# Slot sharing and a new issue order for weight loads, weight sums and operand splits in the down projection

A Trainium2 kernel in Tile, reviewed for correctness before it was run.

## The reference

~~~python
import jax, jax.numpy as jnp
from jax import lax
import numpy as np
D_MODEL = 1024
BATCH = 1
SEQ = 1024
DEPTH = 1
EPS = 1e-6
POOL_WINDOWS = (2, 4, 8, 16)
N_POOL_GROUPS = len(POOL_WINDOWS)
POOL_WIDTH = D_MODEL // 2
POOL_GC = POOL_WIDTH // N_POOL_GROUPS
HEAD_DIM = 64
N_Q_HEADS = (D_MODEL // 2) // HEAD_DIM
N_KV_HEADS = 2
GROUP = N_Q_HEADS // N_KV_HEADS
ATTN_WIDTH = N_Q_HEADS * HEAD_DIM
KV_WIDTH = N_KV_HEADS * HEAD_DIM
WINDOW = 128
BLOCK = 128
NEG_INF = -1e30
ROPE_THETA = 500000.0
ROT_DIM = HEAD_DIM // 4
N_BRANCHES = 2
GATE_WIDTH = N_BRANCHES * D_MODEL
IN_SPLITS = (POOL_WIDTH, POOL_WIDTH + ATTN_WIDTH, POOL_WIDTH + ATTN_WIDTH + KV_WIDTH,
             POOL_WIDTH + ATTN_WIDTH + 2 * KV_WIDTH)
IN_WIDTH = POOL_WIDTH + ATTN_WIDTH + 2 * KV_WIDTH + GATE_WIDTH
D_FF = 4 * D_MODEL
kernel_name = "hybrid_pool_swa_sink_gated_block"
def _rmsnorm(x, g):
    xf = x.astype(jnp.float32)
    r = lax.rsqrt(jnp.mean(xf * xf, axis=-1, keepdims=True) + EPS)
    return (xf * r * g.astype(jnp.float32)).astype(x.dtype)
def _partial_rotary(t, cos, sin):
    half = ROT_DIM // 2
    t1 = t[..., :half]
    t2 = t[..., half:ROT_DIM]
    c = cos[None, :, None, :].astype(t.dtype)
    s = sin[None, :, None, :].astype(t.dtype)
    return jnp.concatenate([t1 * c - t2 * s, t2 * c + t1 * s, t[..., ROT_DIM:]], axis=-1)
def _multiscale_pool(u, w_pool, pool_scale):
    B, S, _ = u.shape
    uf = u.astype(jnp.float32)
    cs = jnp.pad(jnp.cumsum(uf, axis=1), ((0, 0), (1, 0), (0, 0)))
    t = jnp.arange(S)
    pooled = []
    for gi, w in enumerate(POOL_WINDOWS):
        c = cs[..., gi * POOL_GC:(gi + 1) * POOL_GC]
        upper = c[:, 1:]
        lower = jnp.pad(c[:, :S + 1 - w], ((0, 0), (w - 1, 0), (0, 0)))
        count = jnp.minimum(t + 1, w).astype(jnp.float32)[None, :, None]
        pooled.append((upper - lower) / count)
    pooled = jnp.stack(pooled, axis=2)
    diff = (pooled - uf.reshape(B, S, N_POOL_GROUPS, POOL_GC)).astype(u.dtype)
    mixed = jnp.einsum('bsgc,gcd->bsgd', diff, w_pool)
    return mixed.reshape(B, S, POOL_WIDTH) * pool_scale
def _sliding_window_sink_attention(q, k, v, sinks):
    B, S = q.shape[0], q.shape[1]
    nb = S // BLOCK
    qb = q.reshape(B, nb, BLOCK, N_KV_HEADS, GROUP, HEAD_DIM)
    def with_prev(t):
        tb = t.reshape(B, nb, BLOCK, N_KV_HEADS, HEAD_DIM)
        prev = jnp.pad(tb[:, :-1], ((0, 0), (1, 0), (0, 0), (0, 0), (0, 0)))
        return jnp.concatenate([prev, tb], axis=2)
    kk = with_prev(k)
    vv = with_prev(v)
    scale = HEAD_DIM ** -0.5
    s = jnp.einsum('bnqhgd,bnkhd->bnhgqk', qb, kk).astype(jnp.float32) * scale
    qi = jnp.arange(BLOCK)[:, None]
    kj = jnp.arange(2 * BLOCK)[None, :]
    rel = qi + BLOCK - kj
    band = (rel >= 0) & (rel < WINDOW)
    has_prev = (jnp.arange(nb) > 0)[:, None, None] | (kj >= BLOCK)[None]
    valid = band[None] & has_prev
    s = jnp.where(valid[None, :, None, None], s, NEG_INF)
    sink = jnp.broadcast_to(sinks.astype(jnp.float32).reshape(1, 1, N_KV_HEADS, GROUP, 1, 1),
                            s.shape[:-1] + (1,))
    p = jax.nn.softmax(jnp.concatenate([s, sink], axis=-1), axis=-1)[..., :-1]
    o = jnp.einsum('bnhgqk,bnkhd->bnqhgd', p.astype(v.dtype), vv)
    return o.reshape(B, S, ATTN_WIDTH)
def setup_inputs(seed: int = 0) -> dict:
    key = jax.random.key(seed)
    ks = jax.random.split(key, 16)
    nrm = jax.random.normal
    f32 = jnp.float32
    def gain(k):
        return 1.0 + 0.1 * nrm(k, (DEPTH, D_MODEL), f32)
    return {
        "x": nrm(ks[0], (BATCH, SEQ, D_MODEL), f32),
        "g_mix_pre": gain(ks[1]),
        "w_in": nrm(ks[2], (DEPTH, D_MODEL, IN_WIDTH), f32) * D_MODEL ** -0.5,
        "b_in": 0.02 * nrm(ks[3], (DEPTH, IN_WIDTH), f32),
        "w_pool": nrm(ks[4], (DEPTH, N_POOL_GROUPS, POOL_GC, POOL_GC), f32) * POOL_GC ** -0.5,
        "pool_scale": 1.0 + 0.1 * nrm(ks[5], (DEPTH, POOL_WIDTH), f32),
        "attn_sinks": 0.5 * nrm(ks[6], (DEPTH, N_Q_HEADS), f32),
        "w_branch_pool": nrm(ks[7], (DEPTH, POOL_WIDTH, D_MODEL), f32) * POOL_WIDTH ** -0.5,
        "w_branch_attn": nrm(ks[8], (DEPTH, ATTN_WIDTH, D_MODEL), f32) * ATTN_WIDTH ** -0.5,
        "w_out": nrm(ks[9], (DEPTH, D_MODEL, D_MODEL), f32) * D_MODEL ** -0.5,
        "g_mix_post": gain(ks[10]),
        "g_mlp_pre": gain(ks[11]),
        "w_up": nrm(ks[12], (DEPTH, D_MODEL, D_FF), f32) * D_MODEL ** -0.5,
        "w_down": nrm(ks[13], (DEPTH, D_FF, D_MODEL), f32) * D_FF ** -0.5,
        "g_mlp_post": gain(ks[14]),
    }
def reference(x, g_mix_pre, w_in, b_in, w_pool, pool_scale, attn_sinks, w_branch_pool,
              w_branch_attn, w_out, g_mix_post, g_mlp_pre, w_up, w_down, g_mlp_post):
    B, S, _ = x.shape
    pos = jnp.arange(S, dtype=jnp.float32)
    inv_freq = ROPE_THETA ** (-jnp.arange(0, ROT_DIM, 2, dtype=jnp.float32) / ROT_DIM)
    ang = pos[:, None] * inv_freq[None, :]
    cos, sin = jnp.cos(ang), jnp.sin(ang)
    for l in range(DEPTH):
        h = _rmsnorm(x, g_mix_pre[l])
        proj = jnp.einsum('bsd,de->bse', h, w_in[l]) + b_in[l]
        u_pool, q, k, v, gates = jnp.split(proj, IN_SPLITS, axis=-1)
        y_pool = _multiscale_pool(u_pool, w_pool[l], pool_scale[l])
        q = _partial_rotary(q.reshape(B, S, N_Q_HEADS, HEAD_DIM), cos, sin)
        k = _partial_rotary(k.reshape(B, S, N_KV_HEADS, HEAD_DIM), cos, sin)
        v = v.reshape(B, S, N_KV_HEADS, HEAD_DIM)
        y_attn = _sliding_window_sink_attention(
            q.reshape(B, S, N_KV_HEADS, GROUP, HEAD_DIM), k, v, attn_sinks[l])
        g = jax.nn.sigmoid(gates.astype(jnp.float32)).astype(x.dtype)
        g_pool, g_attn = g[..., :D_MODEL], g[..., D_MODEL:]
        merged = (g_pool * jnp.einsum('bsc,cd->bsd', y_pool, w_branch_pool[l])
                  + g_attn * jnp.einsum('bsc,cd->bsd', y_attn, w_branch_attn[l]))
        mix = jnp.einsum('bsd,de->bse', merged, w_out[l])
        x = x + _rmsnorm(mix, g_mix_post[l])
        h2 = _rmsnorm(x, g_mlp_pre[l])
        ff = jnp.einsum('bsf,fd->bsd',
                        jnp.square(jax.nn.relu(jnp.einsum('bsd,df->bsf', h2, w_up[l]))), w_down[l])
        x = x + _rmsnorm(ff, g_mlp_post[l])
    return x
_drawn_inputs = setup_inputs
def setup_inputs(seed=0):
    import zlib
    import numpy as np
    out = dict(_drawn_inputs(seed))
    spreads = {}
    factors = {'b_in': 3.3, 'attn_sinks': 8.0}
    for name, (base, spread) in spreads.items():
        noise = np.random.default_rng([zlib.crc32(name.encode()), seed]).standard_normal(out[name].shape)
        drawn = base * np.exp(spread * noise) if base else spread * noise
        out[name] = __import__('jax').numpy.asarray(drawn.astype(out[name].dtype))
    for name, factor in factors.items():
        out[name] = (out[name] * factor).astype(out[name].dtype)
    return out
~~~

## The kernel before

This version passed the check below.

Parts that the change does not touch are left out, as marked.

~~~python
import numpy as np
from contextlib import ExitStack, nullcontext
import concourse.bass as bass
import concourse.tile as tile
from concourse import mybir
from concourse._compat import with_exitstack
F32 = mybir.dt.float32
F32R = mybir.dt.float32r
AF = mybir.ActivationFunctionType
ALU = mybir.AluOpType
AX = mybir.AxisListType
P = 128
S = 1024
D = 1024
NT = S // P
NK = D // P
EPS = 1e-6
NEG = -1e30
WINDOWS = (2, 4, 8, 16)
NH = 8
HD = 64
ROT = 16
THETA = 500000.0
F = 4096
NF = F // P
HEAD_ORDER = (0, 4, 1, 5, 2, 6, 3, 7)
PASSES = ((0, 0), (0, 1), (1, 0))
C_ID = 0
C_MASK = C_ID + P
C_COS = C_MASK + 2 * P
C_SIN = C_COS + NT * 8
C_CNT = C_SIN + NT * 8
C_N = C_CNT + 16
V_G = 0
V_BU = V_G + 8
V_BG = V_BU + 4
V_PS = V_BG + 16
V_ONE = V_PS + 4
V_N = V_ONE + 1
@with_exitstack
def block_kernel(ctx: ExitStack, tc, xt, x, consts, vecs, sinks, b_qkv, g_post, g_mlp, g_mlp_post,
# ... lines 42 to 44 left out
    cp = ctx.enter_context(tc.tile_pool(name="cp", bufs=1))
    bcp = ctx.enter_context(tc.tile_pool(name="bcp", bufs=2))
    st = ctx.enter_context(tc.tile_pool(name="st", bufs=3))
    wp = ctx.enter_context(tc.tile_pool(name="wp", bufs=6))
    sp = ctx.enter_context(tc.tile_pool(name="sp", bufs=3))
    psa_pool = tc.tile_pool(name="psa", bufs=1, space=bass.MemoryType.PSUM)
# ... lines 51 to 56 left out
    def stage(shape):
        return st.tile([P] + shape, F32, tag="st", name=nm("st"))
    def wslot(shape):
        return wp.tile([P] + shape, F32R, tag="wh", name=nm("wh"))
    yp_pool = tc.tile_pool(name="yy", bufs=4, side="right")
    yy = yp_pool.__enter__()
    ga_ = ctx.enter_context(tc.tile_pool(name="ga", bufs=6))
    ap_pool = tc.tile_pool(name="ap", bufs=1)
    ap_ = ap_pool.__enter__()
    def at(tag, bufs, shape, dt=F32):
        return ap_.tile([P] + shape, dt, tag=tag, name=nm(tag), bufs=bufs)
    def bank(tag, shape=None):
        return psum["pool"].tile([P] + (shape or [512]), F32, tag=tag, name=nm(tag), bufs=psum["bufs"][tag])
    def small(n=8, tag="sm"):
        return sp.tile([P, n], F32, tag=tag, name=nm(tag))
    def flat(t):
        return t.rearrange("p a b -> p (a b)")
    def f32(ap):
        return ap.bitcast(F32)
    def split(hi, lo, src, eng=dve, first=None):
        if first is None:
            act.copy(hi, src)
        else:
            first.tensor_copy(hi, src)
        return eng.tensor_tensor(lo, src, f32(hi), ALU.subtract)
    def rsqrt(out_r, sums, n):
        s = small()
        act.activation(s[:, :n], sums, AF.Sqrt, scale=1.0 / D, bias=eps)
        ms = small()
        dve.tensor_scalar(ms[:, :n], sums, 1.0 / D, EPS, ALU.mult, ALU.add)
        r = small()
        dve.reciprocal(r[:, :n], s[:, :n])
# ... lines 89 to 96 left out
    ROOT_D = D ** -0.5
# ... lines 98 to 116 left out
    cst = cp.tile([P, C_N], F32, name="cst")
    vec = cp.tile([P, V_N], F32, name="vec")
    snk = cp.tile([P, NH], F32, name="snk")
    nsnk = cp.tile([P, NH], F32, name="nsnk")
    r1 = cp.tile([P, NT], F32, name="r1")
    eps = cp.tile([P, 1], F32, name="eps")
# ... lines 123 to 126 left out
    pad = sp.tile([P, 32], F32, name="pad", bufs=1)
# ... lines 128 to 130 left out
    ident = cst[:, C_ID:C_ID + P]
    from_prev = cst[:, C_MASK:C_MASK + P].bitcast(mybir.dt.uint32)
    own_t = cst[:, C_MASK + P:C_MASK + 2 * P]
    neg = pad[:, :1]
    def bcast(src, n):
        t = bcp.tile([P, 1024], F32, tag="bc", name=nm("bc"))
        nc.sync.dma_start(t[:, :n], src.unsqueeze(0).broadcast_to([P, n]))
        return t
    xpool = tc.tile_pool(name="xp", bufs=16, side="right", reuse_waits="tile")
# ... lines 140 to 159 left out
    def scaled(t, xs, gk, th, a, b):
        src = xs[:, th * 512 + a:th * 512 + b]
        act.activation(t[:, 0, a:b], src, AF.Identity, scale=gk)
        dve.scalar_tensor_tensor(t[:, 1, a:b], src, gk, f32(t[:, 0, a:b]), ALU.mult, ALU.subtract)
    later = []
    ssq = small()
    def square_row(n):
# ... lines 167 to 169 left out
    for k in range(NK):
        xs = at("s4", 4, [S])
        ws = stage([768]) if k else ws_first
        if k < 2:
# ... lines 174 to 179 left out
            else:
                nc.sync.dma_start(ws[:, 512:], w_qkv[k][:, 512:])
            later.append((k, xs))
        else:
            nc.sync.dma_start(xs, xt[k])
            nc.sync.dma_start(ws, w_qkv[k])
            if k == 2:
                for i, t in later:
                    nc.sync.dma_start(t[:, 512:], xt[i][:, 512:])
        halves_ = [xp.tile([P, 2, 512], F32R, tag="x", name=nm("x")) for _ in range(2)]
        gk = vec[:, V_G + k:V_G + k + 1]
        q = wslot([2, 512]) if k < 6 else ga_.tile([P, 2, 512], F32R, tag="ga", name=nm("wq"))
        if k % 2 == 0:
            wkv.append(ga_.tile([P, 2, 2, 256], F32R, tag="ga", name=nm("wkv")))
        kv = wkv[-1]
        first = k == 0
        if first:
            split(q[:, 0, :], q[:, 1, :], ws[:, :512], first=dve)
        for a, b in ((0, 256), (256, 512)) if first else ((0, 512),):
            scaled(halves_[0], xs, gk, 0, a, b)
        if not first:
            split(q[:, 0, :], q[:, 1, :], ws[:, :512])
        split(kv[:, 0, k % 2, :], kv[:, 1, k % 2, :], ws[:, 512:])
# ... lines 203 to 210 left out
        if k == 2:
            for i, t in later:
                scaled(xs_[i][1], t, vec[:, V_G + i:V_G + i + 1], 1, 0, 512)
        if k >= 5:
# ... lines 215 to 249 left out
    def tf_of(n):
        if n not in tfs:
            tfs[n] = flat(yy.tile([P, 2, 512], F32, tag="y", name=nm("tf"))) if n in (2, 3, 7) else at("qkv", 3, [1024])
# ... lines 253 to 257 left out
    def rotate(n):
# ... lines 259 to 264 left out
        b = sp.tile([P, 10, 2, 8], F32, tag="rb", name=nm("rb"), bufs=1)
# ... lines 266 to 297 left out
    SCALE = HD ** -0.5
# ... lines 299 to 324 left out
    def softmax_max(n):
        s8 = scores[n].rearrange("p a b k -> p (a b) k")
        nmx, es, den = (sp.tile([P, NH], F32, tag=t, name=nm(t)) for t in ("nmx", "es", "den"))
# ... lines 328 to 359 left out
    WINDOW = ((HD, 0), (3 * HD, 4 * HD))
    def attend_v(n):
        pt, pc = probs.pop(n)
        yt = yy.tile([P, 2, 512], F32, tag="y", name=nm("yt"))
# ... lines 364 to 366 left out
        for j, (kv, v, p, ph) in enumerate(mms):
            c = WINDOW[kv][ph]
            pe.matmul(yb[:, kv], v[:, c:c + P], p[ph][:, 4 * kv:4 * kv + 4].rearrange("p i q -> p (i q)"),
                      start=j < 2, stop=j >= len(mms) - 2)
        act.copy(flat(yt), flat(yb))
        for kv in range(2):
# ... lines 373 to 382 left out
    rb = bcp.tile([P, 1024], F32, tag="bc", name="rb_all")
# ... lines 384 to 402 left out
    OPERAND = {1: "B11", 2: "B21", 3: "B22", 4: "T4", 5: "T1", 6: "T2", 7: "T3"}
    class Pairs:
        def __init__(self, src, big, result, close_first, close0, close1, close_third):
# ... lines 406 to 409 left out
            self.X = {n: [None] * 4 for n in OPERAND.values()}
            self.raw, self.w, self.sums, self.f0, self.b1 = {}, {}, {}, {}, {}
        def load(self, f, t=None):
            t = stage([NK, P]) if t is None else t
            nc.sync.dma_start(t, self.src[f])
            self.raw[f] = t
        def operand(self, p, i):
            r0, r1_ = self.raw[2 * p], self.raw.get(2 * p + 1)
            if i in (5, 6, 3):
                if p not in self.sums:
                    self.sums[p] = ga_.tile([P, 2, 4, P], F32, tag="ga", name=nm("ws"))
                    dve.tensor_tensor(self.sums[p][:, 0], r1_[:, :4], r1_[:, 4:], ALU.add)
                src, s2 = self.sums[p][:, 0], self.sums[p][:, 1]
                if i == 6:
                    dve.tensor_tensor(s2, src, r0[:, :4], ALU.subtract)
                    src = s2
                elif i == 3:
                    src = r0[:, 4:]
                    dve.tensor_tensor(src, src, s2, ALU.subtract)
            elif i == 7:
                src = r0[:, :4]
                dve.tensor_tensor(src, r0[:, :4], r1_[:, :4], ALU.subtract)
# ... lines 432 to 440 left out
        def sums56(self, p):
            r0, r1_ = self.raw[2 * p], self.raw[2 * p + 1]
            t = self.sums[p] = ga_.tile([P, 2, 4, P], F32, tag="ga", name=nm("ws"))
            dve.tensor_tensor(t[:, 0], r1_[:, :4], r1_[:, 4:], ALU.add)
            dve.tensor_tensor(t[:, 1], t[:, 0], r0[:, :4], ALU.subtract)
        def sums37(self, p):
            r0, r1_ = self.raw[2 * p], self.raw[2 * p + 1]
            dve.tensor_tensor(r0[:, 4:], r0[:, 4:], self.sums[p][:, 1], ALU.subtract)
            dve.tensor_tensor(r0[:, :4], r0[:, :4], r1_[:, :4], ALU.subtract)
        def split56(self, p, tile_):
            self.both(p, 5, 6, self.sums.pop(p), tile_)
        def split37(self, p, tile_):
            self.both(p, 7, 3, self.raw[2 * p].rearrange("p (a k) n -> p a k n", a=2), tile_)
# ... lines 454 to 534 left out
    def ar(shape):
        return ga_.tile([P] + shape, F32R, tag="ga", name=nm("ar"))
    def half(p, i):
        if i == 1:
            gt.f0[p] = ga_.tile([P, S], F32, tag="ga", name=nm("f0"))
# ... lines 540 to 562 left out
    def wb_mm(gi):
        whi, wlo = wb[gi]
        t = ga_.tile([P, D], F32, tag="ga", name=nm("wt"))
# ... lines 566 to 579 left out
    def others():
# ... lines 581 to 600 left out
        gt.load(2 * spilled[1])
        steps = [(p, i) for p in spilled + (6, 7) for i in (1, 2)]
        for j, (p, i) in enumerate(steps[:16]):
            if j == 0:
                between[0].append(lambda: gt.operand(*steps[1]))
                between[0].append(lambda: gt.operand(*steps[2]))
            between[0].append(lambda j=j: gt.operand(*steps[j + 3]))
            if i == 1:
                gt.load(2 * steps[j + 4][0])
            gi = 3 - j // 4
            if j in (0, 4, 9, 13):
# ... lines 612 to 631 left out
    def chain_steps(gis):
        for gi in gis:
# ... lines 634 to 637 left out
            elif 2 * step < w:
                t = ga_.tile([P, S], F32, tag="ga", name=nm("t"))
            elif gi == 1:
                t = bq_b
            else:
# ... lines 643 to 682 left out
    def gate_result():
        return flat(yy.tile([P, 2, 512], F32, tag="y", name=nm("z")))
# ... lines 685 to 708 left out
    for kt in range(4):
        for n, (k, th) in (("B11", (kt, 0)), ("B21", (4 + kt, 0)), ("B22", (4 + kt, 1))):
            gt.X[n][kt] = xs_[k][th]
    LOW, HIGH = range(4), range(4, 8)
    with tc.manual_schedule(engines={mybir.EngineType.PE, mybir.EngineType.DVE, mybir.EngineType.Activation}):
# ... lines 714 to 751 left out
        wpt = yy.tile([P, 2, 4, P], F32R, tag="y", name="wpt")
# ... lines 753 to 755 left out
        for n in range(NT):
# ... lines 757 to 773 left out
            else:
                fill(4.0)
                split_gate(0, lambda: xp.tile([P, 2, 512], F32R, tag="x", name=nm("T")))
# ... lines 777 to 802 left out
            if n == 6:
                gt.load(17, yy.tile([P, NK, P], F32, tag="y", name="r17"))
# ... lines 805 to 819 left out
    psum["pool"] = ctx.enter_context(tc.tile_pool(name="ps", bufs=4, space=bass.MemoryType.PSUM,
                                                reuse_waits="tile"))
    psum["bufs"] = {"at": 4, "mm": 4}
    gp_pool = tc.tile_pool(name="gp", bufs=17, reuse_waits="tile")
    gp = gp_pool.__enter__()
    def g32(shape):
        return gp.tile([P] + shape, F32, tag="g", name=nm("g"))
    def gr(shape):
        return gp.tile([P] + shape, F32R, tag="g", name=nm("gr"))
    def g_place():
        return g32([S])
    def load_f0(p):
        f = gt.f0[p] = ga_.tile([P, S], F32, tag="ga", name=nm("f0")) if 1 <= p <= 7 else g32([S])
# ... lines 833 to 835 left out
    def xp_tile(shape):
        return xp.tile([P] + shape, F32R, tag="x", name=nm("wx"))
    def load_pair_of(p):
        gt.load(2 * p)
        gt.load(2 * p + 1, xp.tile([P, NK, P], F32, tag="x", name=nm("r1")) if p < 6 and p % 2 == 0 else g32([NK, P]))
    with tc.manual_schedule(engines={mybir.EngineType.PE, mybir.EngineType.DVE, mybir.EngineType.Activation,
# ... lines 842 to 844 left out
        gt.m1(6, bank("mm"), ga_.tile([P, S], F32, tag="ga", name=nm("f0")))
        gt.split37(8, wslot)
        gt.split56(8, wslot)
        gt.m1(7, bank("mm"), ga_.tile([P, S], F32, tag="ga", name=nm("f0")))
# ... lines 849 to 867 left out
        load_x(3, lambda: flat(yy.tile([P, 2, 512], F32, tag="y", name=nm("xr"))))
# ... lines 869 to 906 left out
    def attn_load(th, kh):
        t = attn_raw[th, kh] = xp.tile([P, 2, 512], F32, tag="x", name=nm("ya"))
# ... lines 909 to 927 left out
    ORDER = ((0, 0), (1, 0), (1, 1), (0, 1))
    def yp_tile(shape):
        return xp.tile([P] + shape, F32R, tag="x", name=nm("yp"))
    STARTS, STEPS = {1: 1, 2: 3, 3: 0, 4: 2}, {3: (1, 1), 4: (0, 3), 5: (3, 3), 6: (3, 2)}
    DIFFS = {4: 1, 5: 0}
    ysp = {}
    MANUAL = {mybir.EngineType.PE, mybir.EngineType.DVE, mybir.EngineType.Activation,
              mybir.EngineType.Pool}
    V, U = slice(512, 1024), slice(0, 512)
    with tc.manual_schedule(engines=MANUAL):
# ... lines 938 to 951 left out
        for p in range(1, 7):
# ... lines 953 to 986 left out
            if p == 6:
                attn_hi("B11", (0, 0), yp_tile)
            gt.split37(p + 1, wslot)
            gate_sigmoid(2 * p - 2, f0)
# ... lines 991 to 996 left out
            if p == 6:
                attn_lo("B11", (0, 0))
                attn_diff((0, 0), (1, 0))
    def gate_load(m):
# ... lines 1001 to 1046 left out
    def ba_m6(p):
        ba_f[p] = ga_.tile([P, S], F32, tag="ga", name=nm("fv"))
# ... lines 1049 to 1068 left out
    with tc.manual_schedule(engines=MANUAL):
# ... lines 1070 to 1081 left out
        dve.tensor_tensor(u2, u2, b6, ALU.add)
        attn_block("B21", (0, 1), yp_tile)
        act.copy(f1[:, U], c)
        gt.mm(e, 6, 3, after=True)
# ... lines 1086 to 1115 left out
        POOLS = (1, 0, 3, 2)
        for p in range(4):
# ... lines 1118 to 1138 left out
            if p == 0:
                attn_block("T4", (0, 1), yp_tile)
                attn_block("B22", (1, 1), ar)
            if 0 < p < 3:
                ba_split(p + 1)
# ... lines 1144 to 1166 left out
    def merged(m):
        zp = zm[m]
        first, second = zp[:, :512], zp[:, 512:]
        if m < 4:
            if m % 2 == 0:
                s3raw.append(ga_.tile([P, 2, 512], F32, tag="ga", name=nm("s3")))
            Am["A11"][m] = split_half(gr, first)
            dve.tensor_tensor(s3raw[m // 2][:, m % 2, :], first, second, ALU.subtract)
        else:
            k = m - 4
            s2, s1 = zm[k][:, :512], zm[k][:, 512:]
            Am["A12"][k] = split_half(ar, first)
            dve.tensor_tensor(s1, second, s1, ALU.subtract)
            dve.tensor_tensor(s2, s2, s1, ALU.add)
    def sum4(k):
        first = zm[4 + k][:, :512]
        dve.tensor_tensor(first, zm[k][:, :512], first, ALU.subtract)
    def wo_rows(c, h, j):
        return w_o[4 * h + 2 * c:4 * h + 2 * c + 2].rearrange("k p n -> p k n")[:, :, 512 * j:512 * j + 512]
# ... lines 1186 to 1191 left out
    def wo_raw(name, c, tile_):
        h, j = {"B11": (0, 0), "B12": (0, 1), "B21": (1, 0), "B22": (1, 1)}[name]
        t = tile_([2, 512])
        nc.sync.dma_start(t, wo_rows(c, h, j))
        return t
    def wo_add(t, name, c):
        h, j = {"B11": (0, 0), "B12": (0, 1), "B21": (1, 0), "B22": (1, 1)}[name]
        nc.gpsimd.dma_start(t, wo_rows(c, h, j), accum_op=ALU.add)
    def wo_early(name):
        return yy.tile([P, D], F32R, tag="y", name=nm(name))
    def wraw(shape):
        return wp.tile([P] + shape, F32, tag="wh", name=nm("qr"))
# ... lines 1204 to 1220 left out
    with tc.manual_schedule(engines=MANUAL):
# ... lines 1222 to 1225 left out
        for m in range(8):
# ... lines 1227 to 1242 left out
            if m == 1:
                q1 = [wo_raw("B11", c, wraw) for c in range(2)]
                for c in range(2):
                    wo_add(q1[c], "B12", c)
            if m in (4, 5):
                b11[m - 4] = wo_raw("B11", m - 4, stage)
            if m in (5, 6):
                wo_split("B11", m - 5, b11[m - 5], wo_early)
    xpool.__exit__(None, None, None)
    xqpool = tc.tile_pool(name="xq", bufs=4, side="right", reuse_waits="tile")
    xq = xqpool.__enter__()
    opool = tc.tile_pool(name="wo", bufs=12, side="right", reuse_waits="tile")
    wo = opool.__enter__()
    def wo_tile(name):
        return wo.tile([P, D], F32R, tag="wo", name=nm(name))
    gpost_b = bcast(g_post, D)
    junk_b = bcp.tile([P, D], F32, tag="bc", name="junk_b")
    b21 = [wo_raw("B21", c, stage) for c in range(2)]
    def mean_sq(src_halves, junk_halves):
        a = small(2, "sq")
# ... lines 1263 to 1280 left out
    osq = sp.tile([P, 2, NT], F32, tag="osq", name="osq", bufs=1)
    nsq = sp.tile([P, NT], F32, tag="nsq", name="nsq", bufs=1)
    orr = sp.tile([P, NT], F32, tag="orr", name="orr", bufs=1)
    ort = sp.tile([P, 7, NT], F32, tag="ort", name="ort", bufs=1)
# ... lines 1285 to 1315 left out
    def build_first(kt, h):
# ... lines 1317 to 1323 left out
        dve.scalar_tensor_tensor(t[:, 1, :], b, g, f32(t[:, 0, :]), ALU.mult, ALU.subtract)
        X["B21" if h else "B11"][kt] = t
    def tr_second(kt):
        return tr_block(1, kt), tr_block(1, 4 + kt)
    def build_second(kt, b12, b22):
        tmp = ga_.tile([P, 2, 512], F32, tag="ga", name=nm("tt"))
# ... lines 1330 to 1338 left out
        dve.scalar_tensor_tensor(t[:, 1, :], b22, g2, f32(t[:, 0, :]), ALU.mult, ALU.subtract)
        X["B22"][kt] = t
        both_splits("T3", "T2", kt, tmp)
        dve.tensor_tensor(r21, r21, t2, ALU.subtract)
    def both_splits(n1, n2, kt, src):
        hi, lo = (yy.tile([P, 2, 512], F32R, tag="y", name=nm(n1)) if kt == 0 else
                  fp.tile([P, 2, 512], F32R, tag="T", name=nm(n1)) for _ in range(2))
# ... lines 1346 to 1353 left out
    def up_close0(m, f):
        act.activation(f[:, 512:], f[:, 512:], AF.Relu)
        act.activation(f, f, AF.Square)
        def store():
# ... lines 1358 to 1360 left out
            s4 = (g32([S]) if m < 2 * NF0 else bcp.tile([P, S], F32, tag="bc", name=nm("s4")))[:, :512]
# ... lines 1362 to 1385 left out
    def e_dram(i, s_):
        return spill[NS * (i // 6) + s_][:, :768].rearrange("p (a b) -> p a b", b=256)
    def flush():
        while stores:
# ... lines 1390 to 1402 left out
    def up_big(shape):
        return xq.tile([P] + shape, F32R, tag="x1", name=nm("wx"))
    up = Pairs(w_up, up_big, lambda: g32([S]), up_close_first, up_close0, up_close1, up_close_third)
    X = up.X
    with tc.manual_schedule(engines=MANUAL):
        bp_mul(7)
        bm = [bank("mm") for _ in range(4)]
        merged(7)
        q3 = [wo_raw("B12", c, wraw) for c in range(2)]
        for c in range(2):
            wo_add(q3[c], "B22", c)
        for t in wo_mm(bm, "A11", "B11"):
            if t == 0:
                wo_split("B21", 0, b21[0], wo_tile)
            elif t == 1:
                wo_split("B21", 1, b21[1], wo_tile)
            else:
                wo_split("Q1", t - 2, q1[t - 2], wo_tile)
                wo_add(q1[t - 2], "B22", t - 2)
            ct[4 + t] = xq.tile([P, D], F32, tag="x1", name=nm("c2"))
            act.copy(ct[4 + t][:, :512], bm[t])
        flip(gpost_b[:, 512:], gpost_b[:, 512:])
        def s12(k):
# ... lines 1426 to 1428 left out
            Am["S1"][k] = hi[:, 512:], lo[:, 512:]
        b22 = [wo_raw("B22", c, stage) for c in range(2)]
        for k in range(4):
            s12(k)
        up.load(0)
        for t in wo_mm(bm, "A12", "B21", True):
            ct[t] = yy.tile([P, D], F32, tag="y", name=nm("c1"))
            act.copy(ct[t][:, :512], bm[t])
            sum4(t)
        for c in range(2):
            wo_split("B22", c, b22[c], wo_tile)
        ba = [bank("at") for _ in range(4)]
        for t in wo_mm(ba, "S1", "Q1"):
            act.copy(ct[4 + t][:, 512:], ba[t])
            Am["A22"][t] = split_half(ar, zm[4 + t][:, 512:])
            if t < 2:
                wo_split("Q2", t, q1[t], wo_tile)
                wo_add(q1[t], "B21", t)
            else:
                for k in (2 * t - 4, 2 * t - 3):
# ... lines 1449 to 1462 left out
    CORE = {mybir.EngineType.PE, mybir.EngineType.DVE, mybir.EngineType.Activation}
    with tc.manual_schedule(engines={mybir.EngineType.PE}):
        for n in range(4):
            load_res(n)
        for t in wo_mm(ba, "S4", "B22", True):
            dve.tensor_tensor(ct[t][:, 512:], ct[4 + t][:, :512], ba[t], ALU.add)
            out_sq(t, 1)
# ... lines 1470 to 1515 left out
    fpool = tc.tile_pool(name="fp", bufs=12, side="right", reuse_waits="tile")
    fp = fpool.__enter__()
    NP = NF // 2
    NF0 = 7
    A_OF = {1: 0, 7: 1, 2: 2, 4: 3, 5: 4, 6: 5, 3: 6}
    B_OF = {"B11": (0, 0), "B12": (0, 1), "B21": (1, 0), "B22": (1, 1)}
    NS = NF // 4
    w_rows = w_dn.rearrange("(s k h) p n -> s h p k n", k=2, h=2)
    f_rows = f_dram.rearrange("(s k) p c n -> s c p k n", k=2)
    early_raw, opers = {}, {}
    def f_block(c, s_):
        return f_rows[s_, c]
# ... lines 1528 to 1530 left out
    def m1_late(p):
        up.m1(p, bank("mm"), bcp.tile([P, S], F32, tag="bc", name=nm("f0")) if p < 6 else None)
# ... lines 1533 to 1591 left out
    up.rest(0, ga_.tile([P, S], F32, tag="ga", name="f1_first"), b6, b7, bank("at"), done=(6, 7),
            b4=bank("mm"))
    for p in range(1, NP):
        first = p < NF0
        last = p == NP - 1
        for i in (6, 5, 7, 4, 3) if first else (1, 6, 2, 7, 5, 4, 3) if last else (1, 6, 2, 5, 7, 4, 3):
            up.operand(p, i)
        if p == NP - 1:
            for s_, (ft, wt) in ((0, (stage([2, 512]), stage([2, 512]))), (1, (stage([2, 512]), g32([2, 512]))),
                                 (2, (g32([2, 512]), g32([2, 512])))):
                nc.sync.dma_start(ft, f_block(A_OF[1], s_))
                nc.sync.dma_start(wt, w_block("B11", s_))
                early_raw[s_] = ft, wt
            fo = wslot([2, 512]), wslot([2, 512])
            split(*fo, early_raw[0][0])
            wo_ = gr([2, 512]), gr([2, 512])
            split(*wo_, early_raw[0][1])
            opers[1, 0] = fo, wo_
        if p < NP - 1:
            load_pair(p + 1)
        if last:
            up.m1(p, bank("at"))
        elif first:
            up.start(p, bank("mm"))
            up.m6(p)
# ... lines 1617 to 1620 left out
        if last:
            b6 = bank("at")
            up.mm(b6, p, 6)
        elif not first:
            up.m6(p)
        if p > 1:
            up.m3(p - 1)
        stores.pop(0)()
        if last:
            up.rest(p, g32([S]), b6, bank("mm"), bank("at"), done=(6,))
            stores.pop(0)()
            continue
        if not first:
            up.m2(p)
        up.m5(p, bank("at"))
        up.m7(p, g32([S]))
    flush()
    gfin_b = bcast(g_mlp_post, D)
    fpool.__exit__(None, None, None)
    gp_pool.__exit__(None, None, None)
    xqpool.__exit__(None, None, None)
    yp_pool.__exit__(None, None, None)
    rpool = tc.tile_pool(name="rp", bufs=24, side="right", reuse_waits="tile")
    rp = rpool.__enter__()
    dl = ctx.enter_context(tc.tile_pool(name="dl", bufs=16, reuse_waits="tile"))
    def acc4(name):
        return [dl.tile([P, 512], F32, tag="acc", name=nm(name), bufs=8) for _ in range(4)]
    def raw_tile_of(shape):
        return dl.tile([P] + shape, F32, tag="raw", name=nm("raw"), bufs=4)
    def raw_tile():
        return raw_tile_of([2, 512])
    sq = sp.tile([P, 2, NT], F32, tag="fsq", name="fsq", bufs=1)
    rr = sp.tile([P, NT], F32, tag="frr", name="frr", bufs=1)
    junk = dl.tile([P, 512], F32, tag="junk", name="junk", bufs=1)
    res, xf = {}, {}
    def held(name, dt=F32):
        return rp.tile([P, 2, 512], dt, tag="w", name=nm(name), bufs=20)
    def resident(name, s_):
        t = held(name)
        nc.sync.dma_start(t, w_block(name, s_))
        res[name, s_] = t
    behind = []
    def later(name, s_):
        with tc.issue_after(behind[0].ins):
            resident(name, s_)
    def operands(i, s_):
        if i == 1 and s_ in early_raw:
            ft, wt = early_raw[s_]
        else:
            ft = stage([2, 512]) if (i, s_) == (1, 3) else raw_tile()
            behind[:] = [nc.sync.dma_start(ft, f_block(A_OF[i], s_))]
            if i == 1:
                resident("B11", s_)
                if s_ - 3 in early_raw:
                    resident("B11", s_ - 3)
            wt = res["B21" if i == 2 else "B22" if i == 3 else "B12" if i == 7 else "B11", s_]
        if i in HALVED:
            quarters(i, s_, ft, wt)
            return
        if i == PRODUCTS[-1] and s_ >= NS - 2:
            fo, wo_ = ([held("hold", F32R) for _ in range(2)] for _ in range(2))
        else:
            fo = wslot([2, 512]), wslot([2, 512])
            wo_ = ar([2, 512]), ar([2, 512])
        split(*fo, ft)
        split(*wo_, wt)
        opers[i, s_] = fo, wo_
    def first_sum(s_):
        dve.tensor_tensor(res["B11", s_], res["B12", s_], res["B11", s_], ALU.subtract)
    def next_sums(s_):
        for n in ("B11", "B12"):
            dve.tensor_tensor(res[n, s_], res["B22", s_], res[n, s_], ALU.subtract)
    def last_sum(s_):
        dve.tensor_tensor(res["B11", s_], res["B21", s_], res["B11", s_], ALU.subtract)
    def quarter_sums(name, s_):
        w = halved(res[name, s_])
        tt = res["T", s_] = rp.tile([P, 4, 256], F32, tag="T", name=nm("T"), bufs=4)
        dve.tensor_tensor(tt[:, 0:2, :], w[:, 1::2, :], w[:, 0:2, :], ALU.subtract)
        dve.tensor_tensor(tt[:, 2, :], w[:, 3, :], tt[:, 0, :], ALU.subtract)
        dve.tensor_tensor(tt[:, 3, :], w[:, 2, :], tt[:, 2, :], ALU.subtract)
    def halved(t):
        return t.rearrange("p k (a b) -> p (k a) b", b=256)
    def quarters(i, s_, ft, wt):
        fs, w = raw_tile_of([3, 256]), halved(wt)
        nc.sync.dma_start(fs, e_dram(i, s_))
        tt = res.pop(("T", s_))
        f2, w2 = [wslot([3, 256]) for _ in range(2)], [ar([4, 256]) for _ in range(2)]
        split(*f2, fs)
        split(*w2, tt)
        w1, f1 = [ar([4, 256]) for _ in range(2)], [wslot([4, 256]) for _ in range(2)]
        for k in (slice(2, 4), slice(0, 1)):
            split(w1[0][:, k, :], w1[1][:, k, :], w[:, k, :])
        split(*f1, halved(ft))
        opers[i, s_] = f1, f2, w1, w2
    PARTS = {1: (0, 0, 2, 0), 2: (0, 2, 2, 2), 3: (1, 2, 2, 3), 4: (0, 3, 3, 3), 5: (1, 0, 3, 0), 6: (1, 1, 3, 2),
             7: (0, 1, 3, 1)}
    ONTO = {2: (0, 0), 3: (0, 1), 4: (2, 0)}
    part = {}
    def block_of(t4, r, j):
        return t4[:, r:r + 2, j * 256:j * 256 + 256]
    def quarters_mm(i, s_):
        o = opers[i, s_]
        order = (5, 6, 3, 1, 7, 2, 4)
        if s_ == 0:
            order = (5, 6, 1, 7, 3, 2, 4) if i == 2 else (5, 6, 1, 3, 7, 2, 4)
# ... lines 1726 to 1730 left out
        for q in order:
            fs, fk, ws, wk = PARTS[q]
            for t in range(2):
                for j, (fh, wh) in enumerate(PASSES):
                    pe.matmul(part[q][:, t, :], o[fs][fh][:, fk, t * P:(t + 1) * P], o[ws][wh][:, wk, :],
                              start=q not in ONTO and (s_, t, j) == (0, 0, 0), stop=(s_, t, j) == (NS - 1, 1, 2),
                              skip_group_check=q in ONTO)
    def quarters_close(to):
# ... lines 1739 to 1747 left out
        dve.tensor_tensor(w, w, d, ALU.add)
    def down_mm(i, s_, bs, after, order, last=(NS - 1, 1)):
        for s2, k2, t in order:
            fo, wo_ = opers[i, s2]
# ... lines 1752 to 1768 left out
    def load_x1(n):
        read_x1(n, held("xf"))
    def square_x1(n):
        t = flat(raw_tile())
        nc.sync.dma_start(t, x1_dram[n])
# ... lines 1774 to 1780 left out
    def add_eps(ns, dj):
        dve.tensor_tensor(sq[:, dj, ns], sq[:, dj, ns], ort[:, 6, ns], ALU.add)
    def fin_out(n, hv):
        if n not in xf:
            read_x1(n, stage([2, 512]))
# ... lines 1786 to 1789 left out
    def last_tile(i, n, b, order):
        t = n - 4
        sums = small(2, "sq")
        b2 = bank("at", [256])
        for h, o in ((0, b[:, :256]), (1, b2)):
# ... lines 1795 to 1802 left out
            else:
                dve.tensor_tensor(u[t][:, c], u[t][:, c], b2, ALU.add)
            act.activation(junk[:, c], u[t][:, c], AF.Square, scale=ROOT_D, accum_out=sums[:, h:h + 1])
        e = small()[:, :1]
        dve.tensor_tensor(e, sq[:, 1, n:n + 1], sums[:, 0:1], ALU.add)
        s, ms, r, t2 = (small()[:, :1] for _ in range(4))
        act.activation(s, sums[:, 1:2], AF.Sqrt, bias=e)
        dve.scalar_tensor_tensor(c11[t], u[t], -0.5, gfin_b[:, :512], ALU.mult, ALU.mult)
        dve.tensor_tensor(ms, sums[:, 1:2], e, ALU.add)
        dve.reciprocal(r, s)
        dve.scalar_tensor_tensor(t2, r, r, ms, ALU.mult, ALU.mult)
        dve.scalar_tensor_tensor(t2, t2, 3.0, r, ALU.subtract, ALU.mult)
        xo = flat(xf[n])
        for q, a, b_, h in ((nc.scalar, 512, 1024, v[t]), (nc.sync, 0, 256, c11[t][:, :256]),
                            (nc.scalar, 256, 512, c11[t][:, 256:])):
            dve.scalar_tensor_tensor(xo[:, a:b_], h, t2, xo[:, a:b_], ALU.mult, ALU.add)
            q.dma_start(out[n][:, a:b_], xo[:, a:b_])
    PRODUCTS = (1, 2, 5, 3, 6, 7, 4)
    HALVED = (2, 6)
    LATE = 3
    LATE_ORDER = ([(5, 0), (5, 1), (6, 0), (7, 0)], [(6, 1), (7, 1)], [(5, 2), (6, 2), (7, 2)],
                  [(4, 3), (5, 3), (6, 3), (7, 3)])
    steps = [(i, s_) for i in PRODUCTS for s_ in range(NS)]
    u4, c4 = (dl.tile([P, 4, 512], F32, tag=n, name=n, bufs=1) for n in ("u4", "c4"))
    u, c11 = ([t4[:, t, :] for t in range(4)] for t4 in (u4, c4))
    v, c12 = acc4("v"), acc4("c12")
    AHEAD = 2
    def after_sixth(t):
        dve.tensor_tensor(c12[t], c12[t], u[t], ALU.add)
        dve.tensor_tensor(v[t], v[t], u[t], ALU.add)
        fin_half(t, 1, c12[t])
        if t == 3:
            add_eps(slice(0, 4), 1)
            rsqrt_sum(rr[:, 0:4], sq[:, 0, 0:4], sq[:, 1, 0:4], 4)
    def after_seventh(t, b):
        dve.tensor_tensor(v[t], v[t], b, ALU.add)
        dve.tensor_tensor(u[t], u[t], b, ALU.add)
        fin_sq(4 + t, 1, v[t])
        if t == 3:
            dve.scalar_tensor_tensor(v[t], v[t], -0.5, gfin_b[:, 512:], ALU.mult, ALU.mult)
            add_eps(slice(4, NT), 1)
            for n in range(4, NT):
                load_x1(n)
        else:
            fin_gain(1, v[t], v[t])
    TAGS = {1: ("at",) * 4, 5: ("at", "mm", "mm", "mm"), 7: ("mm", "at", "at", "at"), 4: ("at", "mm", "mm", "mm")}
    banks = {}
    def extras(j):
        def at(first):
            return 0 <= j - first < NS
        if at(3):
            later("B21", j - 3)
        if at(4):
            quarter_sums("B21", j - 4)
        if at(11):
            later("B12", j - 11)
        if at(12):
            first_sum(j - 12)
        if at(16):
            square_x1(j - 16)
        if at(18):
            later("B22", j - 18)
        if 17 <= j < 21:
            fin_half(j - 17, 0, c11[j - 17])
        if at(20):
            next_sums(j - 20)
        if at(26):
            quarter_sums("B11", j - 26)
        if j == 28:
            scaled_eps()
        if 40 <= j < 44:
            after_sixth(j - 40)
        if at(43):
            later("B21", j - 43)
        if at(44):
            last_sum(j - 44)
        if 44 <= j < 48:
            fin_out(j - 44, (c11, c12))
        if 48 <= j < 52:
            after_seventh(j - 48, banks[7][j - 48])
    def down_step(j, i, s_):
        last = s_ == NS - 1
        if i in HALVED and last:
            with tc.manual_schedule(engines=CORE):
                quarters_mm(i, s_)
                quarters_close(c4 if i == 2 else u4)
        if j + AHEAD < len(steps):
            operands(*steps[j + AHEAD])
        if i in HALVED:
            if not last:
                quarters_mm(i, s_)
            extras(j)
            return
        if s_ == 0 and i in TAGS:
            banks[i] = [bank(tag) for tag in TAGS[i]]
        bs = banks[5 if i == 3 else i]
        if i != 4 or s_ < NS - LATE:
            down_mm(i, s_, bs, i == 3, [(s_, k2, t) for k2 in range(2) for t in range(4)
                                        if (i, s_, t) != (4, NS - LATE - 1, 3)])
        extras(j)
        if not last:
            return
        for t in range(4):
            if i == 1:
                act.copy(u[t], bs[t])
            elif i == 5:
                act.copy(v[t], bs[t])
            elif i == 3:
                act.copy(c12[t], bs[t])
            elif i == 4:
                n = 4 + t
                late = [(s2, k2, t2) for s2, t2 in LATE_ORDER[t] for k2 in range(2)]
                if t == 3:
                    down_mm(i, s_, bs, False, late[:-2], late[-3])
                    with tc.manual_schedule(engines=CORE):
                        last_tile(i, n, bs[t], late[-2:])
                    continue
                down_mm(i, s_, bs, False, late)
                dve.tensor_tensor(u[t], u[t], bs[t], ALU.add)
                fin_sq(n, 0, u[t])
                fin_gain(0, c11[t], u[t])
                rsqrt_sum(rr[:, n:n + 1], sq[:, 0, n:n + 1], sq[:, 1, n:n + 1])
                fin_out(n, (c11, v))
    with tc.manual_schedule(engines={mybir.EngineType.DVE}):
        for j in range(1, AHEAD):
            operands(*steps[j])
        for j, step in enumerate(steps):
            down_step(j, *step)
    rpool.__exit__(None, None, None)
# ... lines 1932 to 1978 left out
def kernel(**inputs):
# ... lines 1980 to 1983 left out
    for name, arr in _layout(inputs):
        arrays[f"in_{name}_dram"] = np.ascontiguousarray(arr)
        args.append(nc.dram_tensor(f"in_{name}_dram", arr.shape, F32, kind="ExternalInput").ap())
    x1 = nc.dram_tensor("x1_dram", (NT, P, D), F32, kind="Internal").ap()
    spill = nc.dram_tensor("spill_dram", (28, P, S), F32, kind="Internal").ap()
    wbp = nc.dram_tensor("wbp_dram", (8, P, 4, P), F32, kind="Internal").ap()
    fd = nc.dram_tensor("f_dram", (NF // 2, P, 7, 512), F32, kind="Internal").ap()
    out = nc.dram_tensor("out_0_dram", (NT, P, D), F32, kind="ExternalOutput").ap()
# ... lines 1992 to 1996 left out
~~~

## The change

The change merges the two tags of the `rp` pool, so that resident weight blocks and the quarter sums draw on one ring of 24 slots. It divides the old `extras` into `loads`, `sums` and `ends`, so that the first B21 blocks are fetched earlier and the sums run ahead of the operand splits that need them. It spreads the x1 squares and the first output tiles over less busy steps. It also splits the last two operand sets of the final product early, so that the tail has less left to do.

~~~diff
--- before.py
+++ after.py
@@ -1653,9 +1653,9 @@
     rr = sp.tile([P, NT], F32, tag="frr", name="frr", bufs=1)
     junk = dl.tile([P, 512], F32, tag="junk", name="junk", bufs=1)
     res, xf = {}, {}
     def held(name, dt=F32):
-        return rp.tile([P, 2, 512], dt, tag="w", name=nm(name), bufs=20)
+        return rp.tile([P, 2, 512], dt, tag="w", name=nm(name))
     def resident(name, s_):
         t = held(name)
         nc.sync.dma_start(t, w_block(name, s_))
         res[name, s_] = t
@@ -1670,10 +1670,8 @@
             ft = stage([2, 512]) if (i, s_) == (1, 3) else raw_tile()
             behind[:] = [nc.sync.dma_start(ft, f_block(A_OF[i], s_))]
             if i == 1:
                 resident("B11", s_)
-                if s_ - 3 in early_raw:
-                    resident("B11", s_ - 3)
             wt = res["B21" if i == 2 else "B22" if i == 3 else "B12" if i == 7 else "B11", s_]
         if i in HALVED:
             quarters(i, s_, ft, wt)
             return
@@ -1686,16 +1684,15 @@
         split(*wo_, wt)
         opers[i, s_] = fo, wo_
     def first_sum(s_):
         dve.tensor_tensor(res["B11", s_], res["B12", s_], res["B11", s_], ALU.subtract)
-    def next_sums(s_):
-        for n in ("B11", "B12"):
-            dve.tensor_tensor(res[n, s_], res["B22", s_], res[n, s_], ALU.subtract)
+    def next_sum(n, s_):
+        dve.tensor_tensor(res[n, s_], res["B22", s_], res[n, s_], ALU.subtract)
     def last_sum(s_):
         dve.tensor_tensor(res["B11", s_], res["B21", s_], res["B11", s_], ALU.subtract)
     def quarter_sums(name, s_):
         w = halved(res[name, s_])
-        tt = res["T", s_] = rp.tile([P, 4, 256], F32, tag="T", name=nm("T"), bufs=4)
+        tt = res["T", s_] = rp.tile([P, 4, 256], F32, tag="w", name=nm("T"))
         dve.tensor_tensor(tt[:, 0:2, :], w[:, 1::2, :], w[:, 0:2, :], ALU.subtract)
         dve.tensor_tensor(tt[:, 2, :], w[:, 3, :], tt[:, 0, :], ALU.subtract)
         dve.tensor_tensor(tt[:, 3, :], w[:, 2, :], tt[:, 2, :], ALU.subtract)
     def halved(t):
@@ -1846,61 +1843,75 @@
         else:
             fin_gain(1, v[t], v[t])
     TAGS = {1: ("at",) * 4, 5: ("at", "mm", "mm", "mm"), 7: ("mm", "at", "at", "at"), 4: ("at", "mm", "mm", "mm")}
     banks = {}
-    def extras(j):
+    LOADS = (("B21", 1, 8), ("B11", 8, 3), ("B12", 11, 8), ("B22", 18, 8), ("B21", 43, 8))
+    def loads(j):
+        for name, first, n in LOADS:
+            if 0 <= j - first < n:
+                later(name, j - first)
+    def sums(j):
         def at(first):
             return 0 <= j - first < NS
         if at(3):
-            later("B21", j - 3)
-        if at(4):
-            quarter_sums("B21", j - 4)
-        if at(11):
-            later("B12", j - 11)
-        if at(12):
-            first_sum(j - 12)
-        if at(16):
-            square_x1(j - 16)
-        if at(18):
-            later("B22", j - 18)
+            quarter_sums("B21", j - 3)
+        if at(13):
+            first_sum(j - 13)
+        if at(21):
+            next_sum("B11", j - 21)
+        if at(23):
+            next_sum("B12", j - 23)
+        if at(26):
+            quarter_sums("B11", j - 26)
+        if at(44):
+            last_sum(j - 44)
+    def ends(j):
         if 17 <= j < 21:
             fin_half(j - 17, 0, c11[j - 17])
-        if at(20):
-            next_sums(j - 20)
-        if at(26):
-            quarter_sums("B11", j - 26)
-        if j == 28:
+        if 24 <= j < 24 + NS:
+            square_x1(j - 24)
+        if j == 36:
             scaled_eps()
         if 40 <= j < 44:
             after_sixth(j - 40)
-        if at(43):
-            later("B21", j - 43)
-        if at(44):
-            last_sum(j - 44)
-        if 44 <= j < 48:
-            fin_out(j - 44, (c11, c12))
+        if j in OUT_AT:
+            fin_out(OUT_AT.index(j), (c11, c12))
         if 48 <= j < 52:
             after_seventh(j - 48, banks[7][j - 48])
+    OUT_AT = (44, 45, 46, 52)
+    def ahead(j):
+        if j == 50:
+            operands(*steps[52])
+            operands(*steps[54])
+            operands(*steps[55])
+        elif j == 51:
+            operands(*steps[53])
+        elif j < 50:
+            operands(*steps[j + AHEAD])
     def down_step(j, i, s_):
         last = s_ == NS - 1
         if i in HALVED and last:
             with tc.manual_schedule(engines=CORE):
                 quarters_mm(i, s_)
                 quarters_close(c4 if i == 2 else u4)
-        if j + AHEAD < len(steps):
-            operands(*steps[j + AHEAD])
+            ahead(j)
+            sums(j)
+        else:
+            sums(j)
+            ahead(j)
+        loads(j)
         if i in HALVED:
             if not last:
                 quarters_mm(i, s_)
-            extras(j)
+            ends(j)
             return
         if s_ == 0 and i in TAGS:
             banks[i] = [bank(tag) for tag in TAGS[i]]
         bs = banks[5 if i == 3 else i]
         if i != 4 or s_ < NS - LATE:
             down_mm(i, s_, bs, i == 3, [(s_, k2, t) for k2 in range(2) for t in range(4)
                                         if (i, s_, t) != (4, NS - LATE - 1, 3)])
-        extras(j)
+        ends(j)
         if not last:
             return
         for t in range(4):
             if i == 1:
~~~

## The check

The check is the build for the chip, then a run in the instruction-level simulator with its race detector on. The run must end, and the outputs must be finite and agree with the reference within bounds. The ways it can end:

A. it passes
B. a data race: two accesses to the same memory (SBUF, PSUM or DRAM) that nothing orders, a PSUM bank conflict among them
C. a semaphore race: a wait that different increments can meet, or an increment or clear that is not ordered with a wait and can change what the wait sees
D. deadlock or hang: instructions wait on each other for ever, whether the build finds the cycle, the simulator stops, or the run times out
E. NaN or inf turns up in an output or on the way
F. wrong values: finite, but they differ from the reference by more than the check allows
G. a read of memory that was never written or still holds another tile's data, or an access out of bounds
H. the build refuses the kernel: no space, an operand or instruction that the hardware rules do not allow, or a check of the builder such as low-precision accumulation
I. the chip stops the program with an error

## The review, before the run

`PRODUCTS = (1, 2, 5, 3, 6, 7, 4)` with `NS = 8` gives 56 steps. Products 1, 2, 5, 3, 6, 7 and 4 start at j = 0, 8, 16, 24, 32, 40 and 48. The risks are a slot deadlock in the merged tag and a changed order between an in-place sum and the split that reads it.

**Slots of tag "w" (24).** DVE is held in program order and now makes first writes here through the T tiles as well as through the `hold` tiles. A load earlier in the code that waits on a later DVE release can therefore deadlock.
- j = 1..10: five B11 blocks arrive with product 1 and three at j = 8..10. B21_s comes at 1+s and T_s at 3+s, and both are freed by `quarters(2, s)` at 6+s. The peak is 15.
- j = 11..25: eight B11 and eight B12 blocks, plus B22_s from 18+s until its last read at 23+s. The peak is 21.
- j = 26..33: each new T_s follows the release of a B22 or an older T. The peak is 21.
- The tail has at most three blocks beside the eight `hold` tiles, and then four `xf` tiles, which fits.

Live tiles never reach 24, so no deadlock follows. Pool space is unchanged: 20+4 slots of 4 KiB become 24 of 4 KiB.

**Other rings.** `wh` and `ga` have six slots each. At j=50 steps 50, 51 and 52 hold two each. Step 53 takes the pair that the matmul of step 50 releases. Steps 54 and 55 use `held`. The `raw` ring of four is read right after each load. PE is not in the manual set outside the two closing blocks, so it can drain operands while DVE waits.

**`behind`.** It is set by `operands(1, 3)` at j=1, before `loads(1)` uses `behind[0]`. Safe.

**Loads before sums.** B21 at 1+s precedes T at 3+s. B11_0..2 at 8..10 and B12 at 11+s precede `first_sum` at 13+s. B22 at 18+s precedes `next_sum` at 21+s and 23+s. The second B21 at 43+s precedes `last_sum` at 44+s. Safe.

**Sums against splits:**
- Product 5 splits at 14+s, after `first_sum` at 13+s. At j=15 `ahead` runs before `sums`, but step (5,1) needs only the sum of j=14. Safe.
- `next_sum("B11", s)` at 21+s follows that split. `quarter_sums("B11")` at 26+s and the split of product 6 at 30+s follow in turn. Safe.
- `next_sum("B12", s)` at 23+s precedes product 7 at 38+s, and the product 3 split of B22_s is at 22+s. Safe.
- Product 4 needs `last_sum(s)`, issued by `if at(44): last_sum(j - 44)`. Steps (4,0) to (4,3) split at 46..49, after sums at 44..47. At j=50, (4,4) and (4,6) have sums at 48 and 50, and `sums(50)` runs before `ahead(50)`. At j=51, (4,5) has its sum at 49.
- `operands(*steps[55])` is also called at j=50. `steps[55]` is (4,7), and its `wt` is `res["B11", 7]`. `last_sum(7)` runs only at j=51. Even its B21_7 load is issued after the split, in `loads(50)`.

In the old code the split of (4,7) ran at j=53, two steps after its sum. Now it reads the block as `next_sum` left it, T2 = B22 − B12 + B11, instead of B21 − T2. Tile keeps the program order of conflicting accesses, so the late subtract simply waits for the read. There is no race and no unwritten read, only the wrong operand.

**Size of the error.** One eighth of product 4's contraction is affected, 256 of 2048 rows. The weight error is 2·T2 − B21, with variance about 4+4+4+1 = 13 times that of one weight. Against a full contraction of 4096 this is roughly 256·13 = 3328 to 4096 in variance. The result enters `u[t]`, so columns 0–511 of rows 512–1023 are wrong by about the size of the branch itself. RMSNorm then spreads some of it to the other half. All values stay finite.

**Remaining moves.** `scaled_eps` at 36 follows the squares at 24..31 and precedes `add_eps` at 43. `fin_out(3)` at 52 precedes the rewrite of `c11[3]` at 55. Both are safe as far as the shown lines tell.

The place that deserves the least trust is `ahead` at j=50 against `last_sum` for block 7.

A 3%, B 1%, C 1%, D 4%, E 1%, F 87%, G 1%, H 1%, I 1%.

Forecast: F.

## The result

The version gave wrong values.

~~~text
output 0 (1, 1024, 1024): relative error 2.339e-01 (under 2e-2 is asked for); farthest at (0, 651, 348): 5.836807727813721 for 1.6362481117248535
~~~

## Why

`PRODUCTS` ends in 4 and `NS` is 8, so `steps[48]` to `steps[55]` are (4,0) to (4,7). For product 4, `operands` takes `res["B11", s_]` as `wt` and splits it into the matmul operands. That block must first be rewritten by `last_sum(s_)`, which turns it into B21 minus the earlier sum.

The sums run at `if at(44): last_sum(j - 44)`, so block 7 gets its sum at j = 51. The new `ahead` contains, under `if j == 50`, the line `operands(*steps[55])`. Step (4,2) at j = 50 takes the else branch of `down_step`, so the order in code is:

- j = 50: `sums(50)` does `last_sum(6)`. Then `ahead(50)` splits (4,4), (4,6) and (4,7). Then `loads(50)` fetches B21 block 7.
- j = 51: `sums(51)` does `last_sum(7)` on a block that product 4 has already split. Nothing shown reads it again.

Tile keeps the dependencies of that order: the in-place subtract waits for the split's reads. The block is written and owned, so no race or unwritten read arises. The value is simply one step too old. `first_sum` and `next_sum` have left B22 − B12 + B11 (call it T2) in the block, where product 4 needs B21 − T2.

The old code split (4,7) at j = 53, through `operands(*steps[j + AHEAD])`, two steps after the sum at j = 51.

**Where it shows.** Product 4 is added in `dve.tensor_tensor(u[t], u[t], bs[t], ALU.add)` and in `last_tile`. It leaves through `c11` for n = 4 + t, that is rows 512–1023, columns 0–511. The reported farthest element, (651, 348), is row tile 5 in that quadrant.

**How large.** The weight error is 2·T2 − B21, with 4+4+4+1 = 13 times one weight's variance, over 256 rows. Against the full contraction of 4096 rows this is 3328/4096 = 0.81 of the branch's variance. If the error is taken as uncorrelated with the branch, the row's mean square grows to about 1.41, and the normaliser shrinks the whole row by about 0.84. The squared error is then about 0.60 in columns 0–511 and 0.025 in the rest, for half the rows: 0.157 on average. If the output's mean square is about 3 (x and two normalised branches) and the tool's figure is a ratio of norms, the estimate is sqrt(0.157/3) ≈ 0.23. The tool gives 2.339e-01.

**Repair.** No repair is shown. The smallest one the evidence supports is to move `operands(*steps[55])` from the `j == 50` branch to the `j == 51` branch of `ahead`. There `sums(51)` runs first, so the split reads the finished block. The move is in time: with `LATE = 3`, products (4,5) to (4,7) are multiplied only in the `LATE_ORDER` block at j = 55. It adds no tile, since (4,7) still uses `held` tiles for its operands. This would cure the cause, not only quiet the check. Not run.

The other early splits are in order: the sum of block 4 is at 48, of block 5 at 49, of block 6 at 50 before the split. The merged "w" tag, the `LOADS` table, the two `next_sum` times, the moved `square_x1` and `OUT_AT` play no part in this account. The run reached its comparison, so the slot changes did not deadlock.

**Not settled.** The message gives one total and one element, so a much smaller second error elsewhere is not excluded. The definition of the relative error and several functions are left out.

## On a chip

It would do the same harm on a chip: the kernel's own order makes the operands of (4,7) from the block before its last subtraction, so rows 512–1023 of the output are wrong, most of all in columns 0–511, and nothing in this fault raises an error. This rests on the code alone; nothing was run on a chip.

## The review in hindsight

The review was right, and in the cause as well as the letter. The deciding step was to list the times of `last_sum(s)` as 44 + s and compare each with the split of (4,s) under the new `ahead`. That left (4,7), split at 50, against a sum at 51.

It then separated wrong values from the neighbouring letters: Tile keeps the code order of conflicting accesses, the late subtract waits for the read, and the block has been written. Its variance estimate, carried through the normaliser as under Why, and its quadrant, rows 512–1023 and columns 0–511, agree with the tool's figure and with the reported element (651, 348).

One small statement is inexact: "PE is not in the manual set outside the two closing blocks". `last_tile` also runs under `engines=CORE`, which includes PE. That block stands at the very end, after every operand split, and does not touch the argument.

## What to carry to other kernels

When work is prefetched by a changed distance, tabulate for every trip the step of the last in-place update and the step of the read, and check the special-cased last trips one by one. Automatic dependency tracking keeps conflicting accesses in the order in which the code is written; it cannot tell that a read was placed before the update it needs. A block that is rewritten in place through several sums is initialised from its first write on, so an early read of it may show up in nothing but the comparison with the reference.
